# A change to a kernel

A Trainium2 kernel in raw Bass. Each change is traced through the code before it is run; then its result is given, and at the end why.

## The inputs

From the reference program:

~~~python
D_MODEL = 1024
BATCH = 1
SEQ = 256
DEPTH = 2
D_MIX = D_MODEL
MLA_HEADS = 4
MLA_NOPE = 128
MLA_ROPE = 64
MLA_V = 128
Q_LORA = 384
KV_LORA = 256
ROPE_BASE = 10000.0
Q_BLOCK = 128
MLA_W = MLA_HEADS * MLA_V
POOL_WINDOWS = (2, 4, 8, 16)
POOL_GROUPS = 4
POOL_CH = 64
POOL_W = POOL_GROUPS * POOL_CH
M_HEADS = 4
M_HEAD_DIM = 64
M_W = M_HEADS * M_HEAD_DIM
M_CONV = 4
M_CHUNK = 64
D_FF = 2816
FFN_CONV = 3
LN_EPS = 1e-5
RMS_EPS = 1e-6
ALPHA = (2 * DEPTH) ** 0.25
BETA = (8 * DEPTH) ** -0.25
IN_SIZES = (Q_LORA, KV_LORA, MLA_ROPE, POOL_W, M_W, M_W, M_W, M_HEADS, M_HEADS)
D_IN = Q_LORA + KV_LORA + MLA_ROPE + POOL_W + 3 * M_W + 2 * M_HEADS
CHUNK = 64
N_PREV_CHUNKS = 8
BAND = (N_PREV_CHUNKS + 1) * CHUNK
BAND_PAD = N_PREV_CHUNKS * CHUNK
D_CONV = D_MODEL // 2
D_ATT = D_MODEL - D_CONV
D_MIX_2 = D_CONV + D_ATT
HEAD_DIM = 64
N_HEADS = D_ATT // HEAD_DIM
CONV_WIDTH = 31
MAX_REL = 128
N_REL = 2 * MAX_REL + 1
D_IN_COLS = 2 * D_CONV + 3 * D_ATT
N_EXPERTS = 8
def setup_inputs(seed=0):
    out = dict(first_inputs(seed))
    for name, value in second_inputs(seed + 1).items():
        if name != "x":
            out[name + "_2"] = value
    return out
def setup_inputs(seed=0):
    import zlib
    import numpy as np
    out = dict(_drawn_inputs(seed))
    spreads = {}
    factors = {'g_qn': 8.0,
     'g_kvn': 8.0,
     's_pool': 8.0,
     'b_mconv': 8.0,
     'b_i': 8.0,
     'g_mh': 8.0,
     'b_fconv': 4.993,
     'norm_mix_g_2': 8.0,
     'norm_ffn_g_2': 3.49,
     'conv_b_2': 5.883,
     'conv_ln_g_2': 8.0,
     'conv_ln_b_2': 8.0,
     'q_norm_g_2': 8.0,
     'k_norm_g_2': 8.0,
     'moe_b_router_2': 31.698}
    for name, (base, spread) in spreads.items():
        noise = np.random.default_rng([zlib.crc32(name.encode()), seed]).standard_normal(out[name].shape)
        drawn = base * np.exp(spread * noise) if base else spread * noise
        out[name] = __import__('jax').numpy.asarray(drawn.astype(out[name].dtype))
    for name, factor in factors.items():
        out[name] = (out[name] * factor).astype(out[name].dtype)
    return out
~~~

## The kernel

This version passes the check below. Parts that the changes do not touch are left out, as marked.

~~~python
from contextlib import ExitStack
import concourse.bass as bass
import numpy as np
from concourse import mybir
F32 = mybir.dt.float32
F32R = mybir.dt.float32r
I32 = mybir.dt.int32
U32 = mybir.dt.uint32
ALU = mybir.AluOpType
ACT = mybir.ActivationFunctionType
AX_X = mybir.AxisListType.X
S = 256
# ... lines 13 to 16 left out
NJ = FF // 128
# ... lines 18 to 23 left out
NHALF = 4
# ... lines 25 to 57 left out
    def up(self, *names):
        self.n += 1
        for name in names:
            self.value[name] = self.n
        return self.sem, 1
# ... lines 63 to 85 left out
    def wait_ge(self, sem, value):
        if value > self.seen.get(sem.name, 0):
            self.seen[sem.name] = value
            self.eng.wait_ge(sem, value)
class Norm:
    def __init__(self, name, src, kt, about, eps, ready, before, direct=2, sq="ACT"):
        self.name, self.src, self.kt, self.about, self.eps = name, src, kt, about, eps
        self.ready, self.before, self.direct, self.sq = ready, before, direct, sq
def build(nc, t, dense=False):
    with ExitStack() as ctx:
        def sb(name, shape, dt=F32):
# ... lines 97 to 114 left out
        hT = sb("hT", [128, 8, S])
        XC = sb("XC", [128, 8, S])
        SQ = sb("SQ", [128, 8, S])
        assert nc.sbuf_base == hT_at + 4 * 3 * 2048
        RS = sb("RS", [128, 3, S])
        RSTD = sb("RSTD", [128, 3, S])
# ... lines 121 to 145 left out
        for at_ in (hT_at, HH_at, base):
# ... lines 147 to 161 left out
        EXTRA = [[nc.alloc_sbuf_tensor_at(f"extra_{x}{i}", [128, 1024], F32R, offset=at_ + 4096 * (x == "lo"))
                  for i, at_ in enumerate(extra_at)] for x in ("hi", "lo")]
        HSH = [over(f"hsh{i}", 12288 + 512 * i, 4, 128) for i in range(2)]
        HSL = [over(f"hsl{i}", 13312 + 512 * i, 4, 128) for i in range(2)]
# ... lines 166 to 178 left out
        a_hi, a_norm, a_proj, a_lstm, a_mla, a_mix, a_ffn, a_mod, a_att, a_rout = (
            Signal(sem(n)) for n in ("weights_hi", "norm_act", "proj_out", "lstm_act", "mla_act", "mix_hi", "ffn_act",
                                     "mod_act", "att_act", "route_act"))
        v_lo, v_norm, v_proj, v_lstm, v_mla, v_mix, v_res, v_ffn, v_mod, v_tap, v_att, v_rout, v_win = (
# ... lines 183 to 191 left out
        signals = [p_w, p_norm, p_lstm, p_mla, p_mod, p_att, p_rout, a_hi, a_norm, a_proj, a_lstm, a_mla, a_mix, a_ffn, a_mod,
                   a_att, a_rout, v_lo, v_norm, v_proj, v_lstm, v_mla, v_mix, v_res, v_ffn, v_mod, v_tap, v_att, v_rout, v_win, g_pad,
                   g_mod, r_w, r_mm, r_hi, r_act, r_vec, d_w, d_mm, d_hi, d_act, d_vec,
                   moe_lo["r"], moe_lo["d"]]
        def C(name):
            o, w = CST[name]
            return cst[:, o:o + w]
# ... lines 199 to 201 left out
        ident, ones = C("ident"), C("ones")
        class Arena:
            def __init__(self):
                self.at = 0
            def get(self, *shape):
                n = int(np.prod(shape))
                assert self.at + n <= AREN, (self.at, n)
                ap = arena[:, self.at:self.at + n]
                self.at += n
                if len(shape) == 1:
                    return ap
                names = "abc"[:len(shape)]
                return ap.rearrange(f"p ({' '.join(names)}) -> p {' '.join(names)}",
                                    **dict(zip(names, shape)))
        def two(ap):
            return ap.rearrange("p (m s) -> p m s", m=2)
# ... lines 218 to 224 stand in the diff
        def chunk(key, src, shape, by):
            CH[key] = len(chunks)
            chunks.append((key, src, shape, by))
        for l in range(DEPTH):
            for c in range(1, 5):
                chunk(("w_in", l, c), t["w_in"][l, c], (8, 256), "col" if c > 1 else None)
            chunk(("w_v", l), t["w_v"][l], (8, 264), "k")
            chunk(("w_xp", l), t["w_xp"][l], (8, 128), "k")
            for c in range(2):
# ... lines 234 to 280 left out
        for n in range(len(chunks)):
# ... lines 282 to 287 left out
            for i in range(2):
                if by == "col":
                    part, kx, ky = raw[:, :, y // 2 * i:y // 2 * (i + 1)], x, y // 2
                else:
                    lo = (x + 1) // 2 * i
# ... lines 293 to 296 left out
                hi, lo_ = (x[:, h, 0:kx * ky] if h < NHALF else y[h - NHALF][:, 0:kx * ky]
                           for x, y in ((whi if n < first_moe else whi_moe, EXTRA[0]),
                                        (wlo if n < first_moe else wlo_moe, EXTRA[1])))
                hi, lo_ = (x.rearrange("p (a b) -> p a b", a=kx) for x in (hi, lo_))
# ... lines 301 to 313 left out
        QP, _, KR = ar.get(2, S), ar.get(2, S), ar.get(2, S)
# ... lines 315 to 356 left out
        HN = ar.get(2, 1024)
# ... lines 358 to 360 left out
        FACC = ar.get(8, S)
# ... lines 362 to 370 left out
        first, second, cmx = lg, sv[:, 96:112].rearrange("p (i e) -> p i e", i=2), sv[:, 46:47]
        wsl = sv[:, 16:24]
        iota = C("iota")
        LT = XC[0:8, 0, :]
        HTP = [[flat(x[i][:, :, :]).rearrange("p (i k s) -> p i k s", i=2, k=4) for x in (XGH, XGL)] for i in range(2)]
        var, dev, inv = small[:, 120:122], small[:, 122:124], small[:, 124:126]
# ... lines 377 to 383 left out
        N["ln0"] = Norm("ln0", xT, 8, True, "eps5", x_in, None, direct=4)
        N["ln1", 0] = Norm(("ln1", 0), xT, 8, True, "eps5", after_out(0), "ln0")
        N["ln2", 0] = Norm(("ln2", 0), xT, 8, True, "eps5", after_down(0), ("ln1", 0))
        N["ln1", 1] = Norm(("ln1", 1), xT, 8, True, "eps5", after_out(1), ("ln2", 0))
        N["ln2", 1] = Norm(("ln2", 1), xT, 8, True, "eps5", after_down(1), ("ln1", 1))
        N["rms0", 0] = Norm(("rms0", 0), xT, 8, False, "eps6", lambda k: a_norm(("ln2", 1), "dst", k), ("ln2", 1), direct=8,
                            sq="DVE")
        N["cln", 0] = Norm(("cln", 0), CA, 4, True, "eps6", lambda k: conv_made(0, k), ("rms0", 0), direct=2)
        N["rms1", 0] = Norm(("rms1", 0), xT, 8, False, "eps6", lambda k: v_res("out2", 0, k), ("cln", 0))
        N["rms0", 1] = Norm(("rms0", 1), xT, 8, False, "eps6", lambda k: v_res("down2", k), ("rms1", 0))
        N["cln", 1] = Norm(("cln", 1), CA, 4, True, "eps6", lambda k: conv_made(1, k), ("rms0", 1), direct=2)
        N["rms1", 1] = Norm(("rms1", 1), xT, 8, False, "eps6", lambda k: v_res("out2", 1, k), ("cln", 1))
        def conv_made(l, m):
            return a_att("conv", l, m) if m >= 1 else v_tap("conv", l, m)
        def squared(s, k):
# ... lines 399 to 407 stand in the diff
        def pe_program(pe):
            freed, held, at = [[] for _ in range(8)], set(), [0]
            def take(*name, until):
                while at[0] % 8 in held:
                    at[0] += 1
                i = at[0] % 8
                at[0] += 1
                for signal, *end in freed[i]:
                    pe.wait_ge(*signal(*end))
                freed[i] = until
                BANK[name] = i
                return PS[i]
            def mm(out, lhsT, rhs, start, stop):
                return pe.matmul(out, lhsT, rhs, start=start, stop=stop, skip_group_check=True)
            def mm3(out, a, b, start, stop):
                mm(out, a[0], b[0], start, False)
                mm(out, a[0], b[1], False, False)
                return mm(out, a[1], b[0], False, stop)
            def half(n, i):
# ... lines 427 to 434 stand in the diff
                    held.add(BANK[s.name, "pilot"])
                    pe.wait_ge(s_cst, 16)
                    pe.wait_ge(*s.ready(0))
                    mm(b[:, 0:S], C("i128"), s.src[:, 0, :], True, True).then_inc(*p_norm.up((s.name, "pilot")))
            def busy(n, *name):
                b = take("busy", *name, until=[])
                pe.wait_ge(s_cst, 16)
                for _ in range(n):
                    mm(b[:, 0:S], C("i128"), cst[:, 0:S], True, True)
            def warm(n):
                b = take("warm", until=[])
                pe.wait_ge(*g_pad("zeros"))
                for _ in range(n):
                    mm(b[:, 0:S], RS[:, 1, 0:128], RS[:, 2, :], True, True)
            def norm_finish(s, pause=lambda: None, end=6, sums=()):
                made[0] = s.name
                banks = [take(s.name, "mean", until=[(v_norm, s.name, "cen", s.kt // 2 - 1)])] if s.about else [None]
                banks.append(take(s.name, "sums", until=[(v_norm, s.name, "var")] if s.about else [(a_norm, s.name, "dev")]))
                if s.about:
                    held.discard(BANK[s.name, "pilot"])
                lim = s.kt - s.direct
# ... lines 456 to 466 stand in the diff
                        else:
                            pe.wait_ge(*(squared(s, k) if i else v_norm(s.name, "xc", k)))
                            src = (SQ if i else XC)[:, k, :]
                        tm = mm(banks[i][:, 0:S], C("i128"), src, k == tiles[0], k == tiles[-1])
                        if k == tiles[-1]:
                            tm.then_inc(*p_norm.up((s.name, "sums" if i else "mean")))
                pause()
                pause()
                for g in sums:
                    mod_sums(g)
                if end:
                    busy(end, s.name)
            def pair_whole(key, until):
                n = CH[key]
# ... lines 481 to 490 stand in the diff
                b = take(*key, until=until)
                for m in range(2):
                    w = half(n, m)
                    for k in range(8):
                        pe.wait_ge(*ready_h(src, k))
                        tm = mm3(b[:, S * m:S * m + S], [x[:, k, :] for x in w], H(k), k == 0, k == 7)
                    tm.then_inc(*p_w.up(("half", n, m), (*key, m)))
            def pair_by_tiles(key, src, until):
                n = CH[key]
                b = take(*key, until=until)
                held.add(BANK[key])
                for m in range(2):
                    w = half(n, m)
                    for k in range(8):
                        pe.wait_ge(*ready_h(src, k))
# ... lines 506 to 510 left out
            def single(key, made, until, order=(4, 5, 6, 7, 0, 1, 2, 3), between=lambda: None):
                n = CH[key]
                for m in range(2):
# ... lines 514 to 517 left out
                    for i, k in enumerate(order):
                        pe.wait_ge(*made(k))
                        tm = mm3(b[:, 0:S], [x[:, k, :] for x in w], H(k), i == 0, i == 7)
                    tm.then_inc(*p_w.up(("half", n, m), (*key, m)))
            def downs(key, m, until):
                b = take(*key, m, until=until)
                n = 0
                for c in range(2):
                    at_ = CH[(*key, m, c)]
                    for i in range(2):
                        w = half(at_, i)
                        for k in range(w[0].shape[1]):
# ... lines 530 to 532 left out
                        tm.then_inc(*p_w.up(("half", at_, i), (*key, m, c, i)))
# ... lines 534 to 549 left out
                norm_tile(N["ln0"], k)
            busy(2, "start")
            norm_finish(N["ln0"])
            for l in range(DEPTH):
                src = IN[l]
# ... lines 555 to 654 left out
                for h in range(4):
                    b = take("selh", l, h, until=[(v_lstm, "ex1", l, h)])
                    pe.wait_ge(*v_lstm("M", l))
                    mm(b[:, 0:S], C("selh")[:, 128 * h:128 * h + 128], xT[:, 7, :], True, True).then_inc(*p_lstm.up(("selh", l, h)))
# ... lines 659 to 676 left out
                for h in range(4):
                    b = take("pT", l, h, until=[(a_mla, "pt", l, h)])
                    for x, (u, p) in enumerate((at_of(UNITS1, S1, h, 0), at_of(UNITS1, S1, h, 1), at_of(UNITS1, S1, h, 1))):
                        pe.wait_ge(*v_mla("divided", l, u))
                        lo = 128 * (x == 2)
# ... lines 682 to 722 left out
                               between=lambda: norm_tile(N["ln1", l], 0) if c == 1 else None)
# ... lines 724 to 733 left out
                        norm_tile(N["ln2", l], k)
                norm_finish(N["ln2", l], end=MOD_GAP[l, "ln2"][1], sums=MOD_GAP[l, "ln2"][0])
            for l in range(DEPTH):
                norm_finish(N["rms0", l], end=MOD_GAP[l, "rms0"][1], sums=MOD_GAP[l, "rms0"][0])
                src = ("rms0", l)
# ... lines 739 to 800 left out
                for h in range(8):
                    b = take("pT2", l, h, until=[(a_att, "pt", l, h)])
                    for x, (u, p) in enumerate((at_of(UNITS2, S2, h, 0), at_of(UNITS2, S2, h, 1), at_of(UNITS2, S2, h, 1))):
                        pe.wait_ge(*v_att("divided", l, u))
                        lo = 128 * (x == 2)
# ... lines 806 to 870 left out
            for k in range(8):
                pe.wait_ge(*whole_h(k))
                tm = mm(b[0:8, 0:S], w[:, k, :], hT[:, k, :], k == 0, k == 7)
            tm.then_inc(*p_w.up(("raw", n), ("router",)))
            for i in range(2):
# ... lines 876 to 881 left out
                for g in range(2):
                    b = take("hn", i, g, until=[(v_rout, "hnl", i, g)])
                    for k in range(4):
                        tm = pe.transpose(b[:, 128 * k:128 * k + 128], hT[:, 4 * g + k, 128 * i:128 * i + 128], ident)
# ... lines 886 to 888 left out
            mm(b[:, 0:16].rearrange("p (i e) -> p i e", i=2), C("earlier"), msk, True, False)
            mm(b[:, 8:24].rearrange("p (i e) -> p i e", i=2), ones, msk[:, 0, :].unsqueeze(1).broadcast_to([128, 2, 8]), False,
# ... lines 891 to 894 left out
        def at_of(units, S_all, h, qt):
            for u, (q, heads) in enumerate(units):
# ... lines 897 to 900 left out
        def act_split(a, n, used=p_w, made=a_hi, halves=range(2)):
            a.wait_ge(*ARRIVED[n])
            for i in halves:
                hi, _, part, before = HALVES[n, i]
                if before is not None:
                    a.wait_ge(*used("half", *before))
                a.activation(hi, part, ACT.Copy).then_inc(*made.up(("hi", n, i)))
        def act_program(a):
# ... lines 909 to 917 left out
            def norm_tile(s, k):
                if k == (FIRST_ORDER[0] if s.name == "ln0" else s.kt - 1):
                    a.wait_ge(s_cst, 16)
                    a.activation(small[:, 127:128], C("eps5"), ACT.Sqrt)
                if s.sq == "ACT":
                    src = XC if s.about else s.src
                    a.wait_ge(*(v_norm(s.name, "xc", k) if s.about else s.ready(k)))
                    a.activation(SQ[:, k, :], src[:, k, :], ACT.Square).then_inc(*a_norm.up((s.name, "sq", k)))
            def norm_dev(s):
                a.wait_ge(s_cst, 16)
                b = PS[BANK[s.name, "sums"]]
# ... lines 929 to 946 stand in the diff
                        a.activation(HH[:, k:k + 2, :], dst[:, k:k + 2, :], ACT.Copy).then_inc(
                            *a_norm.up((s.name, "hh", k), (s.name, "hh", k + 1)))
            def proj(name, dst, b, func=ACT.Copy, scale=1.0):
                a.activation(dst, b, func, scale=scale).then_inc(*a_proj.up(name))
            def hi_of_mix(k, src, name):
                a.activation(HH[:, k, :], src, ACT.Copy).then_inc(*a_mix.up(name))
            a.dma_start(cst[:, 0:CST_HEAD], t["cst"][:, 0:CST_HEAD]).then_inc(s_cst, 16)
            a.dma_start(vec[:, :], t["vec"]).then_inc(s_vec, 16)
            a.dma_start(cst[:, CST_HEAD:], t["cst"][:, CST_HEAD:]).then_inc(s_cst2, 16)
            for k in FIRST_ORDER:
                norm_tile(N["ln0"], k)
            norm_dev(N["ln0"])
            split(CH["w_in", 0, 2], (0,))
            affine(N["ln0"], hT, lambda k: W("ln0_g", k), lambda k: W("ln0_b", k))
            split(CH["w_in", 0, 2], (1,))
            for l in range(DEPTH):
# ... lines 963 to 980 left out
                a.activation(dev4[:, 0:2], PS[BANK["q_sums", l]][:, 0:2], ACT.Sqrt, bias=C("eps6"), scale=1.0 / 384).then_inc(
                    *a_mla.up(("dev_q", l)))
                a.wait_ge(*p_mla("kv_sums", l))
                a.activation(dev4[:, 2:4], PS[BANK["kv_sums", l]][:, 0:2], ACT.Sqrt, bias=C("eps6"), scale=1.0 / 256).then_inc(
# ... lines 985 to 998 left out
                a.activation(ee, ee, ACT.Ln, bias=1.0).then_inc(*a_lstm.up(("ee", l)))
# ... lines 1000 to 1012 left out
                def soften(us):
                    for u in us:
# ... lines 1015 to 1017 left out
                        for i in range(nh):
                            a.activation(s3[:, i, :], s3[:, i, :], ACT.Exp, bias=st[:, 16 * u + 4 + i:16 * u + 5 + i],
                                         scale=1.0, accum_out=st[:, 16 * u + 8 + i:16 * u + 9 + i]).then_inc(
                                *a_mla.up(("exp", l, u, i)))
                soften((0, 1))
                for x, dst in enumerate((QM, KM)):
                    a.wait_ge(*p_lstm("qk", l, x))
                    a.activation(dst[:, :, :], two(PS[BANK["qk", l, x]][:, :]), ACT.Copy,
                                 scale=1.0 if x == 0 else 0.125).then_inc(*a_lstm.up(("qk", l, x)))
# ... lines 1027 to 1030 left out
                a.activation(floor, b[:, 8:16], ACT.Exp, scale=-1.0).then_inc(*a_lstm.up(("floor", l)))
# ... lines 1032 to 1036 left out
                for h in range(4):
                    a.wait_ge(*v_lstm("ex0", l, h))
                    a.activation(EX[:, h, 0:S], EX[:, h, 0:S], ACT.Exp, bias=acol[:, h:h + 1], scale=-1.0).then_inc(
                        *a_lstm.up(("ex0", l, h)))
                    a.wait_ge(*v_lstm("ex1", l, h))
                    a.activation(EX[:, h, S:384], EX[:, h, S:384], ACT.Exp, bias=acol[:, 4 + h:5 + h], scale=-1.0).then_inc(
# ... lines 1043 to 1059 left out
                a.wait_ge(*v_lstm("centred", l))
# ... lines 1061 to 1066 left out
                a.activation(hdev, tot, ACT.Sqrt, bias=C("eps5"), scale=1.0 / 64).then_inc(*a_lstm.up(("hdev", l)))
# ... lines 1068 to 1079 left out
                        norm_tile(N["ln1", l], k)
# ... lines 1081 to 1085 left out
                for j in range(NJ):
# ... lines 1087 to 1091 left out
                    a.activation(gc, b[:, S:512], ACT.Identity, bias=W(f"b_fconv{l}", j),
                                 scale=W(f"w_fconv{l}", 2 * NJ + j)).then_inc(*a_ffn.up(("tap", l, j)))
# ... lines 1094 to 1105 left out
                        norm_tile(N["ln2", l], k)
# ... lines 1107 to 1111 left out
            def rms_modulated(which, l):
# ... lines 1113 to 1115 left out
                a.wait_ge(*v_norm(s.name, "amod"))
                affine(s, hT, lambda k: amod[:, which, k:k + 1], lambda k: modT[:, l, sh + k:sh + k + 1],
                       then=(which, l) == (1, 1))
            for l in range(DEPTH):
# ... lines 1120 to 1127 left out
                def convolved(m):
                    a.wait_ge(*p_att("taps", l, m))
                    a.activation(CA[:, m, :], PS[BANK["taps", l, m]][:, 0:S], ACT.Identity, bias=W(f"conv_b{l}", m)).then_inc(
# ... lines 1131 to 1136 left out
                def unit_heads(x):
                    a.wait_ge(*v_att("ssum", l, x))
                    a.activation(sdev, ssum, ACT.Sqrt, bias=C("eps6"), scale=1.0 / 64).then_inc(*a_att.up(("sdev", l, x)))
                def turned(x):
                    for i in range(2):
                        a.wait_ge(*p_att("qkT", l, x, i))
                        a.activation(QK[x][:, :, 128 * i:128 * i + 128],
                                     PS[BANK["qkT", l, x, i]][:, :].rearrange("p (c s) -> p c s", c=4), ACT.Copy,
                                     scale=W(f"{'qk'[x]}n_g{l}")).then_inc(*a_att.up(("qk", l, x, i)))
# ... lines 1146 to 1187 left out
                for j in range(2):
                    for m in (2 * j, 2 * j + 1):
                        a.wait_ge(*v_norm(s.name, "nrm", m))
                        a.activation(XC[:, m, :], XC[:, m, :], ACT.Silu, bias=W(f"cln_b{l}", m),
                                     scale=W(f"cln_g{l}", m)).then_inc(*a_norm.up((s.name, "silu", m)))
                        a.wait_ge(*a_norm(s.name, "silu", m))
# ... lines 1194 to 1199 left out
                        norm_tile(N["rms1", l], k)
# ... lines 1201 to 1221 left out
                    norm_tile(N["rms0", 1], m)
# ... lines 1223 to 1230 left out
        def select(v, e):
            v.wait_ge(*v_rout("pos"))
            v.wait_ge(*a_norm(("rms1", 1), "dst", 7))
            for i in range(2):
                v.tensor_scalar(PSEL[:, i, e, :], iota, pos[:, i, e:e + 1], None, ALU.is_equal).then_inc(*r_vec.up(("select", e)))
        def dve_split(v, n, made=a_hi, done=v_lo, halves=range(2)):
            for i in halves:
                hi, lo, part, _ = HALVES[n, i]
                v.wait_ge(*made("hi", n, i))
                v.tensor_tensor(lo, part, hi.bitcast(F32), ALU.subtract).then_inc(*done.up(("lo", n, i)))
        def dve_program(v):
# ... lines 1242 to 1250 left out
            def norm_add(s, i, k):
                x = SQ if i else XC if s.about else s.src
                if k == 1:
                    if s.before is not None:
                        v.wait_ge(*p_norm(s.before, "sums"))
                    v.wait_ge(*(squared(s, 0) if i else v_norm(s.name, "xc", 0)))
                else:
                    v.wait_ge(*v_norm(s.name, "acc", i, k - 1))
                v.wait_ge(*(squared(s, k) if i else v_norm(s.name, "xc", k)))
                v.tensor_tensor(RSTD[:, 1 + i, :], x[:, 0, :] if k == 1 else RSTD[:, 1 + i, :], x[:, k, :], ALU.add).then_inc(
                    *v_norm.up((s.name, "acc", i, k)))
            def norm_tile(s, k):
                src = s.src
                v.wait_ge(*s.ready(k))
                if s.about:
                    v.wait_ge(*p_norm(s.name, "pilot"))
                    v.tensor_tensor(XC[:, k, :], src[:, k, :], PS[BANK[s.name, "pilot"]][:, 0:S], ALU.subtract).then_inc(
                        *v_norm.up((s.name, "xc", k)))
                if s.sq == "DVE":
                    v.tensor_tensor(SQ[:, k, :], src[:, k, :], src[:, k, :], ALU.mult).then_inc(*v_norm.up((s.name, "sq", k)))
                if s.name == "ln0":
                    return
                lim = s.kt - s.direct
                if s.about and 0 < k < lim:
                    norm_add(s, 0, k)
                if 1 < k <= lim and k - 1 < lim:
                    norm_add(s, 1, k - 1)
            def diagonal(cols2, out):
                return v.tensor_tensor(two(out), ident.unsqueeze(1).broadcast_to([128, 2, 128]),
                                       cols2.unsqueeze(2).broadcast_to([128, 2, 128]), ALU.mult)
            def norm_finish(s):
                js = [(2 * j, 2 * j + 2) for j in range(s.kt // 2)]
                src = s.src
                b = PS[BANK[s.name, "sums"]]
                def centred(j):
                    lo, hi = js[j]
# ... lines 1287 to 1299 stand in the diff
                for j, (lo, hi) in enumerate(js):
                    if s.about:
                        if j > 0:
                            centred(j)
                        v.wait_ge(*v_norm(s.name, "cen", j))
                    for ks in ((lo,), (hi - 1,)) if j == 0 else (range(lo, hi),):
                        k = slice(ks[0], ks[-1] + 1)
                        v.tensor_tensor(XC[:, k, :], src[:, k, :], bc(RSTD[:, 0, :], len(ks)), ALU.mult).then_inc(
                            *v_norm.up(*((s.name, "nrm", x) for x in ks)))
            def low_parts(s):
                for k in range(0, 8, 2):
                    v.wait_ge(*a_norm(s.name, "hh", k + 1))
                    v.tensor_tensor(HL[:, k:k + 2, :], hT[:, k:k + 2, :], HH[:, k:k + 2, :].bitcast(F32), ALU.subtract).then_inc(
                        *v_norm.up((s.name, "hl", k), (s.name, "hl", k + 1)))
# ... lines 1314 to 1336 left out
            def low_of_mix(k, src, name):
                v.wait_ge(*a_mix(*name))
                v.tensor_tensor(HL[:, k, :], src, HH[:, k, :].bitcast(F32), ALU.subtract).then_inc(*v_mix.up(name))
            def rotated(l, b, dst, key, before):
# ... lines 1341 to 1344 left out
                v.tensor_tensor(t53, two(b[:, :]), bc(C("cos"), 2), ALU.mult).then_inc(*v_proj.up(("cos", l, key)))
                v.tensor_tensor(t54, two(b[:, :]), bc(C("sin"), 2), ALU.mult).then_inc(*v_proj.up(("rot", l, key)))
                v.wait_ge(*v_proj("rot", l, key))
                v.tensor_tensor(dst[:, 0, :], T5[:, 0, 0:S], T5[:, 1, S:512], ALU.subtract).then_inc(*v_proj.up(("rot0", l, key)))
                v.tensor_tensor(dst[:, 1, :], T5[:, 0, S:512], T5[:, 1, 0:S], ALU.add).then_inc(*v_proj.up(("rotated", l, key)))
            def softmax(l, u, S_u, b, nh, scale, bias, stat, products, made, exps):
# ... lines 1351 to 1353 left out
                v.scalar_tensor_tensor(s3, b[:, :].rearrange("p (h k) -> p h k", h=nh), scale, bias, ALU.mult, ALU.add).then_inc(
                    *made.up(("masked", l, u)))
                v.wait_ge(*made("masked", l, u))
                v.reduce_max(mx, s3, AX_X).then_inc(*made.up(("rmax", l, u)))
                v.wait_ge(*made("rmax", l, u))
                v.tensor_scalar(nm, mx, -1.0, None, ALU.mult).then_inc(*made.up(("max", l, u)))
                def divide():
                    v.wait_ge(*exps("exp", l, u, nh - 1))
                    v.reciprocal(ri, sm).then_inc(*made.up(("ri", l, u)))
                    v.wait_ge(*made("ri", l, u))
                    v.tensor_tensor(s3, s3, ri.unsqueeze(2).broadcast_to([128, nh, 512 // nh]), ALU.mult).then_inc(
# ... lines 1365 to 1367 left out
                norm_tile(N["ln0"], k)
# ... lines 1369 to 1375 left out
            for l in range(DEPTH):
# ... lines 1377 to 1380 left out
                v.reciprocal(inv4[:, 0:2], dev4[:, 0:2]).then_inc(*v_mla.up(("inv_q", l)))
                v.wait_ge(*v_mla("inv_q", l))
                diagonal(inv4[:, 0:2], RS[:, 1, :]).then_inc(*v_mla.up(("diag", l, 0)))
                v.wait_ge(*a_mla("dev_kv", l))
                v.reciprocal(inv4[:, 2:4], dev4[:, 2:4]).then_inc(*v_mla.up(("inv_kv", l)))
                v.wait_ge(*v_mla("inv_kv", l))
                diagonal(inv4[:, 2:4], RS[:, 2, :]).then_inc(*v_mla.up(("diag", l, 1)))
# ... lines 1388 to 1399 left out
                for i in range(2):
                    v.tensor_tensor(BD[i], KR[:, i, :].unsqueeze(1).broadcast_to([128, 4, S]),
                                    rowh.unsqueeze(2).broadcast_to([128, 4, S]), ALU.mult).then_inc(*v_mla.up(("bd", l)))
# ... lines 1403 to 1416 left out
                v.scalar_tensor_tensor(lf, fp, 0.0, ee, ALU.min, ALU.subtract).then_inc(*v_lstm.up(("lf", l)))
                v.wait_ge(*v_lstm("lf", l))
                v.tensor_tensor_scan(Bc, ones[0:4, 0:1].broadcast_to([4, S]), lf, 0.0, ALU.mult, ALU.add).then_inc(
                    *v_lstm.up(("B", l)))
                v.wait_ge(*v_lstm("B", l))
                v.tensor_tensor(aa, li, Bc, ALU.subtract).then_inc(*v_lstm.up(("a", l)))
# ... lines 1423 to 1448 left out
                v.tensor_tensor(P1[:, :, 16:272], P1[:, :, 16:272], XP[:, :, 16:272], ALU.subtract).then_inc(*v_win.up(("py", l)))
# ... lines 1450 to 1488 left out
                v.reciprocal(den, rden).then_inc(*v_lstm.up(("rden", l)))
# ... lines 1490 to 1499 left out
                v.tensor_tensor(HM, HM, each(tot), ALU.subtract).then_inc(*v_lstm.up(("centred", l)))
# ... lines 1501 to 1503 left out
                v.reciprocal(hinv, hdev).then_inc(*v_lstm.up(("hinv", l)))
# ... lines 1505 to 1526 left out
                        norm_tile(N["ln1", l], k)
# ... lines 1528 to 1533 left out
                def gated(key, bank, j):
# ... lines 1535 to 1538 left out
                    v.tensor_tensor(MIDL[:, j, :], gc, MIDH[:, j, :].bitcast(F32), ALU.subtract).then_inc(
# ... lines 1540 to 1562 left out
                        norm_tile(N["ln2", l], k)
# ... lines 1564 to 1568 left out
                        norm_tile(N["rms0", 0], k)
# ... lines 1570 to 1590 left out
            for l in range(DEPTH):
# ... lines 1592 to 1613 left out
                def stacked(m):
# ... lines 1615 to 1617 left out
                    v.tensor_tensor(STK[m], W(f"conv_s{l}", 32 * (m - 1), 32).unsqueeze(2).broadcast_to([128, 32, 32]),
                                    rows32.unsqueeze(1).broadcast_to([128, 32, 32]), ALU.mult).then_inc(
# ... lines 1620 to 1631 left out
                def unit_heads(x):
# ... lines 1633 to 1637 left out
                    v.reciprocal(sinv, sdev).then_inc(*v_att.up(("sinv", l, x)))
                    v.wait_ge(*v_att("sinv", l, x))
                    for i in range(2):
                        v.tensor_tensor(QT[:, 2 * x + i, :].rearrange("p (h d) -> p h d", h=8),
                                        PS[BANK["rows", l, x, i]][:, :].rearrange("p (h d) -> p h d", h=8),
                                        sinv[:, 8 * i:8 * i + 8].unsqueeze(2).broadcast_to([128, 8, 64]), ALU.mult).then_inc(
# ... lines 1644 to 1694 left out
                        norm_tile(N["rms1", l], 2 * c + m)
# ... lines 1696 to 1722 left out
                    norm_tile(N["rms0", 1], m)
            def low_of_rows(i):
                for g in range(2):
                    h = slice(512 * g, 512 * g + 512)
                    v.wait_ge(*a_rout("hn", i, g))
                    v.tensor_tensor(HNL[:, i, h], PS[BANK["hn", i, g]][:, :], HNH[:, i, h].bitcast(F32), ALU.subtract).then_inc(
# ... lines 1729 to 1732 left out
            v.tensor_tensor(lg, PS[BANK["logits",]][:, 0:16].rearrange("p (i e) -> p i e", i=2),
                            W("brout", 0, 8).unsqueeze(1).broadcast_to([128, 2, 8]), ALU.add).then_inc(*v_rout.up(("lg",)))
# ... lines 1735 to 1742 left out
            v.tensor_tensor(dif, mx8[:, :, 1], mx8[:, :, 0], ALU.subtract).then_inc(*v_rout.up(("dif",)))
            v.wait_ge(*v_rout("ixf"))
            for rank, dst in enumerate((first, second)):
                v.tensor_tensor(dst, iota[:, 0:8].unsqueeze(1).broadcast_to([128, 2, 8]),
                                ixf[:, :, rank:rank + 1].broadcast_to([128, 2, 8]), ALU.is_equal).then_inc(
                    *v_rout.up(("chosen", rank)))
            v.wait_ge(*v_rout("chosen", 1))
            v.tensor_tensor(msk, first, second, ALU.add).then_inc(*v_rout.up(("msk", 1)))
# ... lines 1751 to 1754 left out
            v.reciprocal(w0, wden).then_inc(*v_rout.up(("w0",)))
# ... lines 1756 to 1768 left out
            v.tensor_tensor(cmb, first, w0.unsqueeze(2).broadcast_to([128, 2, 8]), ALU.mult).then_inc(*v_rout.up(("weight0",)))
            v.wait_ge(*v_rout("w1"))
            v.tensor_tensor(second, second, w1.unsqueeze(2).broadcast_to([128, 2, 8]), ALU.mult).then_inc(*v_rout.up(("weight1",)))
# ... lines 1772 to 1775 left out
        def pool_program(g):
            g.memset(RS[:, 1:3, :], 0.0).then_inc(*g_pad.up(("zeros",)))
            g.wait_ge(s_cst, 16)
            for l in range(DEPTH):
                g.wait_ge(*ready_h(IN[l], 7))
                for p in (XV[:, :, :, 64:65], XP[:, :, 0:16], P1[:, :, 0:16], P2[:, :, 0:16], P3[:, :, 0:16]):
                    g.memset(p, 1.0 if p is not None and len(p.shape) == 4 else 0.0).then_inc(*g_pad.up(("pads", l)))
            for l in range(DEPTH):
                for k in range(8):
                    g.wait_ge(*(a_norm(("ln2", 1), "dst", k) if l == 0 else v_res("down2", k)))
# ... lines 1786 to 1788 left out
        def sp_program(sp):
            for s, lo in ((s_x, 0), (s_x2, 4)):
                sp.dma_start(xT[:, lo:lo + 4, :], t["xT"][:, lo:lo + 4, :]).then_inc(s, 16)
# ... lines 1792 to 1814 left out
            for n, (_, src, (a, b), _) in enumerate(chunks):
# ... lines 1816 to 1827 left out
                sp.dma_start(raw_tile(n), src.rearrange("p (a b) -> p a b", a=a)).then_inc(s_slot[slot_of(n)], 16)
# ... lines 1829 to 1848 left out
        def pe_routed(pe, tail):
# ... lines 1850 to 1859 left out
            def mm(out, lhsT, rhs, start, stop):
                return pe.matmul(out, lhsT, rhs, start=start, stop=stop, skip_group_check=True)
# ... lines 1862 to 1865 left out
            def half(n, i):
                pe.wait_ge(*(lo_made if n < first_moe + 2 else lambda *x: moe_lo["r"]("lo", *x))(n, i))
# ... lines 1868 to 2017 left out
        def dve_routed(v):
# ... lines 2019 to 2030 left out
            def scatter(e, gs):
                for g in gs:
                    dst, b = flat(FACC[:, 2 * g:2 * g + 2, :]), PS[BANK["facc", e, g]]
                    v.wait_ge(*r_mm("facc", e, g))
                    if e == 0:
                        v.tensor_copy(dst, b[:, :]).then_inc(*r_vec.up(("facc", e, g)))
                    else:
                        v.wait_ge(*r_vec("facc", e - 1, g))
                        v.tensor_tensor(dst, dst, b[:, :], ALU.add).then_inc(*r_vec.up(("facc", e, g)))
# ... lines 2040 to 2044 left out
            for n in steps:
# ... lines 2046 to 2049 left out
                if n > 0:
                    hi, lo = (flat(x[(n - 1) % 2][:, :, :]) for x in (HSH, HSL))
                    v.wait_ge(*r_hi("hst", n - 1))
                    v.tensor_tensor(lo, PS[BANK["turn", n - 1]][:, :], hi.bitcast(F32), ALU.subtract).then_inc(
# ... lines 2054 to 2075 left out
                if n > 0:
# ... lines 2077 to 2079 left out
                    if f == END:
# ... lines 2081 to 2083 left out
                        for h in range(2):
                            v.wait_ge(*r_act("ysh", e, h))
                            c = slice(512 * h, 512 * h + 512)
                            v.tensor_tensor(YSL[:, c], PS[4 + h][:, :], YSH[:, c].bitcast(F32), ALU.subtract).then_inc(
# ... lines 2088 to 2092 left out
        def pe_everywhere(pe, tail):
# ... lines 2094 to 2097 left out
            def half(n, i):
                pe.wait_ge(*(lo_made if n < first_moe + 2 else lambda *x: moe_lo["d"]("lo", *x))(n, i))
# ... lines 2100 to 2144 left out
        def act_everywhere(a):
# ... lines 2146 to 2148 left out
            a.wait_ge(*a_norm(("rms1", 1), "dst", 7))
            for k in range(0, 8, 2):
                a.activation(HH[:, k:k + 2, :], hT[:, k:k + 2, :], ACT.Copy).then_inc(*d_hi.up(("hh", k)))
# ... lines 2152 to 2172 left out
        def dve_everywhere(v):
# ... lines 2174 to 2181 left out
            for n in steps:
                if n < len(seq):
# ... lines 2184 to 2186 left out
                    for i in range(2):
# ... lines 2188 to 2190 left out
                        hi, lo = (z[:, i, :, :].rearrange("p k s -> p (k s)") for z in HTP[n % 2])
                        v.wait_ge(*d_hi("ht", n, i))
                        v.tensor_tensor(lo, PS[i][:, :], hi.bitcast(F32), ALU.subtract).then_inc(*d_vec.up(("ht", n, i)))
                if n > 0:
# ... lines 2195 to 2197 left out
                    if f == END:
                        for i in range(2):
                            for h in range(2):
                                dst, src = HN[:, i, 512 * h:512 * h + 512], PS[4 + 2 * i + h][:, :]
# ... lines 2202 to 2355 left out
    up = x["w_up"].reshape(DEPTH, D, 2, NJ, 128).transpose(0, 1, 3, 2, 4).reshape(DEPTH, D, 2 * FF)
# ... lines 2357 to 2387 left out
    for name, shape in shapes.items():
# ... lines 2389 to 2408 left out
~~~

## The check

Each version is built for the chip and then run in the instruction-level simulator with its race detector on. The run must end, and the outputs must be finite and agree with the reference within bounds. A version can fail by a data race, a semaphore race, a deadlock, NaN or inf, wrong values, a read of memory that it has not written, or a refusal by the build. The simulator fills memory that was never written with NaN and refuses most reads of bytes that still belong to an earlier tile.

## Change 1, to the kernel above

~~~diff
--- before.py
+++ after.py
@@ -218,7 +218,8 @@
         def flat(ap):
             return ap.rearrange("p a b -> p (a b)")
         def bc(ap, n):
-            return ap.unsqueeze(1).broadcast_to([128, n, S])
+            return ap.unsqueeze(1).broadcast_to([128, n, ap.shape[-1]])
+        TOK = (slice(0, S // 2), slice(S // 2, S))
         def H(k, lo=0, hi=S):
             return HH[:, k, lo:hi], HL[:, k, lo:hi]
         chunks, CH = [], {}
@@ -399,9 +400,11 @@
             return v_norm(s.name, "sq", k) if s.sq == "DVE" else a_norm(s.name, "sq", k)
         def ready_h(s, k):
             return v_norm(s, "hl", k)
+        HALVED = ("ln0", ("ln1", 0), ("ln2", 0), ("ln1", 1), ("rms0", 0), ("rms1", 0), ("rms0", 1))
+        EARLY = HALVED[1:4]
         IN = {0: "ln0", 1: ("ln2", 0)}
         FIRST_ORDER = (4, 5, 6, 7, 0, 1, 2, 3)
-        MOD_GAP = {(0, "ln1"): ((), 6), (0, "ln2"): ((2,), 5), (1, "ln1"): ((3,), 5), (1, "ln2"): ((6,), 10),
+        MOD_GAP = {(0, "ln1"): ((), 6), (0, "ln2"): ((2,), 3), (1, "ln1"): ((3,), 3), (1, "ln2"): ((6,), 10),
                    (0, "rms0"): ((7,), 2), (1, "rms0"): ((10,), 4)}
         LATE_MOD = 11
         BANK = {}
@@ -427,8 +430,8 @@
                 pe.wait_ge(*lo_made(n, i))
                 return HALVES[n, i][0:2]
             made = [None]
-            def whole_h(k):
-                return a_norm(made[0], "dst", k)
+            def whole_h(k, x=1):
+                return a_norm(made[0], "dst", k, x)
             def norm_tile(s, k):
                 if s.about and k == 0:
                     b = take(s.name, "pilot", until=[(v_norm, s.name, "xc", s.kt - 1)])
@@ -456,11 +459,11 @@
                 tiles = ([None] if lim > 0 else []) + list(range(lim, s.kt))
                 if s.name == "ln0":
                     tiles = tiles[1:] + tiles[:1]
+                turns = [(k, i) for k in tiles for i in range(2) if s.about or i]
+                if s.name in EARLY:
+                    turns = [(None, 0), (lim, 0), (None, 1), (lim + 1, 0), (lim, 1), (lim + 1, 1)]
                 pe.wait_ge(s_cst, 16)
-                for k in tiles:
-                    for i in range(2):
-                        if i == 0 and not s.about:
-                            continue
+                for k, i in turns:
                         if k is None:
                             pe.wait_ge(*v_norm(s.name, "acc", i, lim - 1))
                             src = RSTD[:, 1 + i, :]
@@ -481,10 +484,16 @@
                 b = take(*key, until=until)
                 w = raw_tile(n)
                 pe.wait_ge(*ARRIVED[n])
-                for k in range(8):
+                for x in range(2):
+                    for k in range(4):
+                        pe.wait_ge(*whole_h(k, x))
+                        for m in range(2):
+                            at_ = S * m + 128 * x
+                            mm(b[:, at_:at_ + 128], w[:, k, 128 * m:128 * m + 128], hT[:, k, TOK[x]], x + k + m == 0, False)
+                for k in range(4, 8):
                     pe.wait_ge(*whole_h(k))
                     for m in range(2):
-                        tm = mm(b[:, S * m:S * m + S], w[:, k, 128 * m:128 * m + 128], hT[:, k, :], k + m == 0, k == 7)
+                        tm = mm(b[:, S * m:S * m + S], w[:, k, 128 * m:128 * m + 128], hT[:, k, :], False, k == 7)
                 tm.then_inc(*p_w.up(("raw", n), (*key, 0), (*key, 1)))
             def pair(key, src, until):
                 n = CH[key]
@@ -929,18 +938,27 @@
                 if s.about:
                     a.wait_ge(*p_norm(s.name, "mean"))
                     a.activation(RS[:, 0, :], PS[BANK[s.name, "mean"]][:, 0:S], ACT.Square, scale=1.0 / s.kt).then_inc(*a_norm.up((s.name, "mean2")))
-                    a.wait_ge(*v_norm(s.name, "var"))
-                    a.activation(RSTD[:, 0, :], RSTD[:, 0, :], ACT.Sqrt, bias=C(s.eps)).then_inc(*a_norm.up((s.name, "dev")))
+                    for x, ts in enumerate(TOK if s.name in HALVED else (slice(0, S),)):
+                        a.wait_ge(*v_norm(s.name, "var", x))
+                        a.activation(RSTD[:, 0, ts], RSTD[:, 0, ts], ACT.Sqrt, bias=C(s.eps)).then_inc(
+                            *a_norm.up((s.name, "dev", x), (s.name, "dev")))
                 else:
                     a.wait_ge(*p_norm(s.name, "sums"))
-                    a.activation(RSTD[:, 0, :], b[:, 0:S], ACT.Sqrt, bias=C(s.eps), scale=1.0 / s.kt).then_inc(
-                        *a_norm.up((s.name, "dev")))
+                    for x, ts in enumerate(TOK if s.name in HALVED else (slice(0, S),)):
+                        a.activation(RSTD[:, 0, ts], b[:, ts], ACT.Sqrt, bias=C(s.eps), scale=1.0 / s.kt).then_inc(
+                            *a_norm.up((s.name, "dev", x), (s.name, "dev")))
             def affine(s, dst, gain, bias, then=False):
                 a.wait_ge(s_vec, 16)
-                for k in range(8):
+                first = 4 if s.name in HALVED else 0
+                for x, ts in enumerate(TOK):
+                    for k in range(first):
+                        a.wait_ge(*v_norm(s.name, "nrm", k, x))
+                        a.activation(dst[:, k, ts], XC[:, k, ts], ACT.Identity, bias=bias(k), scale=gain(k)).then_inc(
+                            *a_norm.up((s.name, "dst", k, x), (s.name, "dst", k)))
+                for k in range(first, 8):
                     a.wait_ge(*v_norm(s.name, "nrm", k))
                     a.activation(dst[:, k, :], XC[:, k, :], ACT.Identity, bias=bias(k), scale=gain(k)).then_inc(
-                        *a_norm.up((s.name, "dst", k)))
+                        *a_norm.up((s.name, "dst", k), (s.name, "dst", k, 1)))
                 if not then:
                     for k in range(0, 8, 2):
                         a.wait_ge(*a_norm(s.name, "dst", k + 1))
@@ -1287,13 +1305,40 @@
                     v.wait_ge(*p_norm(s.name, "mean"))
                     v.scalar_tensor_tensor(XC[:, lo:hi, :], bc(PS[BANK[s.name, "mean"]][:, 0:S], 2), -1.0 / s.kt, XC[:, lo:hi, :], ALU.mult,
                                            ALU.add).then_inc(*v_norm.up((s.name, "cen", j)))
+                early = s.name in EARLY
                 if s.about:
                     src = XC
+                    if early:
+                        centred(0)
                     v.wait_ge(*p_norm(s.name, "sums"))
                     v.wait_ge(*a_norm(s.name, "mean2"))
-                    v.scalar_tensor_tensor(RSTD[:, 0, :], b[:, 0:S], 1.0 / s.kt, RS[:, 0, :], ALU.mult, ALU.subtract).then_inc(
-                        *v_norm.up((s.name, "var")))
-                    centred(0)
+                    for x, ts in enumerate(TOK if s.name in HALVED else (slice(0, S),)):
+                        v.scalar_tensor_tensor(RSTD[:, 0, ts], b[:, ts], 1.0 / s.kt, RS[:, 0, ts], ALU.mult, ALU.subtract).then_inc(
+                            *v_norm.up((s.name, "var", x), (s.name, "var")))
+                    centred(1 if early else 0)
+                if s.name in HALVED:
+                    for x, ts in enumerate(TOK):
+                        v.wait_ge(*a_norm(s.name, "dev", x))
+                        v.reciprocal(RSTD[:, 0, ts], RSTD[:, 0, ts]).then_inc(*v_norm.up((s.name, "rstd", x)))
+                        v.wait_ge(*v_norm(s.name, "rstd", x))
+                        for k in (range(0, 1), range(1, 2), range(2, 4)) if x == 0 else (range(0, 2), range(2, 4)):
+                            if s.about and k[0] == 0:
+                                v.wait_ge(*v_norm(s.name, "cen", 0))
+                            if s.about and k[0] == 2:
+                                if x == 0 and not early:
+                                    centred(1)
+                                v.wait_ge(*v_norm(s.name, "cen", 1))
+                            ks = slice(k[0], k[-1] + 1)
+                            v.tensor_tensor(XC[:, ks, ts], src[:, ks, ts], bc(RSTD[:, 0, ts], len(k)), ALU.mult).then_inc(
+                                *v_norm.up(*((s.name, "nrm", y, x) for y in k)))
+                    for j in (2, 3):
+                        lo, hi = js[j]
+                        if s.about:
+                            centred(j)
+                            v.wait_ge(*v_norm(s.name, "cen", j))
+                        v.tensor_tensor(XC[:, lo:hi, :], src[:, lo:hi, :], bc(RSTD[:, 0, :], 2), ALU.mult).then_inc(
+                            *v_norm.up((s.name, "nrm", lo), (s.name, "nrm", lo + 1)))
+                    return
                 v.wait_ge(*a_norm(s.name, "dev"))
                 v.reciprocal(RSTD[:, 0, :], RSTD[:, 0, :]).then_inc(*v_norm.up((s.name, "rstd")))
                 v.wait_ge(*v_norm(s.name, "rstd"))
~~~

### Trace

1. The diff, in order.
 - `bc` takes its width from `ap.shape[-1]`; `TOK` holds the token halves 0:128 and 128:256.
 - `HALVED` (seven norms) and `EARLY` (`ln1,0`, `ln2,0`, `ln1,1`) are new; two `MOD_GAP` counts go from 5 to 3.
 - `whole_h` waits on `("dst", k, x)`.
 - PE `norm_finish` uses a `turns` list, reordered for `EARLY`; banks "mean" and "sums".
 - `pair_whole` splits k 0..3 into two token halves of one bank.
 - ACT `norm_dev` and `affine` work by halves (`RSTD[:, 0]`, `XC`, `dst`).
 - DVE `norm_finish` does var, reciprocal and nrm by halves; `centred(0)` runs earlier for `EARLY`.

2. Widths. `bc(RSTD[:, 0, ts], len(k))` has shape [128, n, 128], matching `XC[:, ks, ts]`. The old calls pass width 256: `PS[..][:, 0:S]`, `RSTD[:, 0, :]`, and `C("cos")`, which had to broadcast to S before. Closed.

3. Names with two increments. `up` gives the latest count to every name listed. `(s.name, "dev")` is raised at x=0 and x=1, so its final value is the second count, and likewise `"var"` and `("dst", k)`. Bank releases use `"var"` and `"dev"`, hence the second half. On ACT, `a_norm(s.name, "dst", k + 1)` is asked only after both halves are issued. How the value table is filled before the PE program reads it is in omitted lines; the old code already waits across engines this way, and no name here gets a smaller final value.

4. Does every waited name exist? For `ln0`, `affine` has first=4: k 0..3 raise `("dst",k,0)` and `("dst",k,1)`, and k 4..7 raise `("dst",k,1)`. For a norm outside `HALVED`, first=0: no k raises x=0 and all raise x=1. The router calls `whole_h(k)` after `("rms1",1)`, so x=1, which exists. `pair_whole` asks for x=0 and needs a halved norm in `made[0]`; its callers are left out. Non-halved `cln` raises `("var",0)` and `("dev",0)`, which are what ACT waits on, and DVE falls through to the old wait on `"dev"`. Closed as far as printed.

5. `pair_whole` flags. At x=0,k=0,m=0 the start flag is True, at columns 0:128. The Trainium skill's PSUM page states that this clears written-bits over the whole bank for the quadrants written. The next, m=1 at 256:384, overwrites because its bits are clear; k=1 accumulates. At x=1,k=0 columns 128:256 and 384:512 are still clear, so they overwrite. For k=4..7 all 512 columns are set and accumulate. The start is not repeated, so no partial sum is lost. Each half reads `hT[:, k, TOK[x]]` after that half's `dst`. Sound.

6. `EARLY` turns. kt=8, direct=2, lim=6, tiles = [None, 6, 7]. Turns are (None,0), (6,0), (None,1), (7,0), (6,1), (7,1). Mean starts at (None,0) and stops at (7,0), raising "mean"; sums starts at (None,1) and stops at (7,1), raising "sums". Each bank gets three matmuls with the right start. Could PE and DVE block each other? (None,1) needs acc 1,5, issued in `norm_tile` k=6 right after xc 6; (7,0) needs xc 7, later. DVE needs "mean" only in `norm_finish`. No cycle.

7. Does early `centred(0)` overwrite `XC[:, 0:2]` while ACT still squares it? DVE's `norm_add(s, 1, 1)` waits for `squared` 0 and 1, and it runs in `norm_tile` k=2, before. PE reads only XC 6 and 7 for the means. DVE's own sums of XC 0 and 1 are closed by the acc chain, which PE waited on before raising "mean". Ordered.

8. `centred(1)` touches XC 2,3, whose squares were waited for in the adds. `centred(2)` and `centred(3)` run after the "sums" wait, behind PE's reads and ACT's squares. Ordered.

9. Is the "mean" bank shared? ACT reads it under `a.wait_ge(*p_norm(s.name, "mean"))` for `mean2`, and `centred(0)` reads it under the same wait. Formerly `a_norm(s.name, "mean2")` preceded DVE's read; for `EARLY` it comes after. So two engines may read one bank with nothing between them. The Trainium skill's PSUM page says reads against reads in one bank and quadrant collide on silicon. No byte is written by either: as a memory race there is no conflicting pair, and both see finished data. Whether the detector counts two reads as a bank conflict is not settled by printed lines. PE does not write the bank again until "cen" 3, which follows DVE's `mean2` wait. This stays the open point.

10. DVE halves. var x writes `RSTD[:, 0, ts]`; ACT waits for `("var", x)`, takes the root in place and raises `("dev", x)`; DVE waits for it, inverts, and waits for `("rstd", x)`. Trips at x=0: k {0}, {1}, {2,3}; for non-early, `centred(1)` comes before {2,3}, with the `cen` wait. At x=1: {0,1}, {2,3}. Then j=2,3 over all tokens, after rstd 1. Every tile 0..7 is normalised once per half. ACT reads of half 0 and DVE writes of half 1 touch disjoint bytes.

11. RMS norms. For those in `HALVED`, ACT roots both halves from the sums bank, release is at the second `"dev"`, and DVE reads `xT` and writes `XC`. `RSTD[:, 0]` is rewritten by ACT only after its earlier `affine` waited for nrm 7. Operands are plain SBUF/PSUM fp32 on DVE and ACT, legal for both.

12. Weighing. Counts, flags, halves and overwrites close. The riskiest new access is DVE's early read of the mean bank beside ACT's `mean2` read. Its data are closed by the `p_norm` "mean" wait on both engines and its reuse by "cen" 3, but the read pair itself is unordered. Since neither writes, a pass is the likelier forecast, with a bank conflict report as the main alternative.

Verdict before the run: it passes the check (chance of passing: 64 in 100).

### Result

The version failed with a data race.

~~~text
PsumBankConflict: PSUM bank conflict (core 0): Activation READ(bank7) and the earlier DVE READ(bank7) both use PSUM bank 7, partitions 0-31, and nothing orders them: the earlier instruction is DVE instruction #176 and engine Activation is only synchronized with DVE instructions through #175.
Prior Instruction I-30685 : DVE TensorScalarPtr wait:S[norm_sums]>=5 out=[dt.float32@XC_set:[[2048, 128], [1, 512]]] in=[dt.float32@bank7_set:[[512, 128], [0, 2], [1, 256]], -0.125, dt.float32@XC_set:[[2048, 128], [1, 512]]] op0=AluOpType.mult reverse0=False op1=AluOpType.add reverse1=False apply_transpose=False is_tensor_scalar_addr=False is_scalar_tensor_tensor=True is_tensor_tensor_scan=False negate_second_output=False  update:S[norm_dve]++1
Current Instruction I-24860 : ACT Activation wait:S[norm_sums]>=5 out=[dt.float32@RS_set:[[768, 128], [1, 256]]] in=[dt.float32@bank7_set:[[512, 128], [1, 256]], 0, 0.125, 0] func=ActivationFunctionType.Square  update:S[norm_act]++1
~~~

## Trying a fix

Step 9 found it: the earlier DVE instruction #176 is the `-0.125` read in `centred(0)`, the current Activation one the `mean2` Square, both on bank7 behind `norm_sums` 5. The early call needs DVE's `mean2` wait ahead of it; `centred(1)` and later calls already have it.

~~~diff
--- before.py
+++ after.py
@@ -1310,4 +1310,5 @@
                     src = XC
                     if early:
+                        v.wait_ge(*a_norm(s.name, "mean2"))
                         centred(0)
                     v.wait_ge(*p_norm(s.name, "sums"))
~~~

DVE now reads the mean bank only after ACT's Square has completed, and still before its wait for the sums. No cycle arises: `mean2` needs only PE's mean, and ACT's squares before it need `xc` tiles that DVE has already issued. The later `mean2` wait becomes redundant. The remaining risk is another fault behind this one, in the halved `hT` writes or omitted callers, which the first failure could have hidden. Chance of passing: 84 in 100.

The patched version passed the check.

The run confirms that the added wait orders the bank's two readers and that no second fault shows in this check; the patched version was not run on a chip. The patch cures the fault. It gives up the overlap of the early `centred(0)` with ACT's `mean2` Square and with the ACT instructions ahead of that Square, such as the last tiles' squares. Both early centrings are kept, and `centred(0)` still stands ahead of DVE's wait for "sums".

## Why change 1 failed

The deciding rule is on the Trainium skill's PSUM page: two engines' accesses to one bank and quadrant must be ordered, reads against reads included. Before the change, `centred(0)` stood after the `mean2` wait and the var instruction, which gave that order.

A run on a chip can go wrong too: the skill page measures ScalarE reads overlapping VectorE reads in one bank and quadrant as raising `PSUM_COLLISION`, with readers mostly getting wrong data.

The trace in hindsight. Step 9 found the exact pair and the lost order: "Formerly `a_norm(s.name, "mean2")` preceded DVE's read; for `EARLY` it comes after." It then set the rule aside with "No byte is written by either" and called the detector's view unsettled. Step 12 repeated that and forecast a pass.

What was assumed is that a conflict needs a write, although the page that step 9 itself cited includes reads against reads.

Step 7 ended "Ordered", which holds for `XC` but passed over the bank operand of the same instruction. Step 6's count of the mean bank's matmuls holds. Step 4 has a slip that does not bear on the result: for a norm such as `cln`, ACT waits on `("var", 0)` alone, and `("dev", 0)` is a name that ACT itself raises. Step 11's ground is incomplete for the `rms1` norms, which also does not bear on the result: the norm before them is `cln`, with four tiles and no `affine`, and there it is the wait for `nrm` ahead of each `ACT.Silu`, up to tile 3, that keeps ACT's rewrite of `RSTD[:, 0]` behind DVE's reads. The patched version passed, so no second fault was hidden from this check.

To carry over. When a change moves a PSUM read ahead of a wait on another engine, check that bank and quadrant for that engine's reads as well as its writes; two readers on different engines, released by one signal, still need an order between them.
